# A change to a kernel

A Trainium2 kernel in Tile. Each change is traced through the code before it is run; then its result is given, and at the end why.

## The inputs

From the reference program:

~~~python
D_MODEL = 2048
BATCH = 1
SEQ = 1024
DEPTH = 1
GMLP_CHUNK = 128
GMLP_GROUPS = 4
GMLP_GROUP_DIM = 128
GMLP_WIDTH = GMLP_GROUPS * GMLP_GROUP_DIM
DN_HEADS = 8
DN_HEAD_DIM = 128
DN_WIDTH = DN_HEADS * DN_HEAD_DIM
DN_CONV = 4
DN_CHUNK = 64
XA_HEADS = 4
XA_HEAD_DIM = 128
XA_WIDTH = XA_HEADS * XA_HEAD_DIM
N_MEM = 256
MIX_WIDTH = GMLP_WIDTH + DN_WIDTH + XA_WIDTH
EPS = 1e-6
SEG_WIDTHS = (GMLP_WIDTH, GMLP_WIDTH, GMLP_WIDTH,
              DN_WIDTH, DN_WIDTH, DN_WIDTH, DN_WIDTH, DN_HEADS, DN_HEADS,
              XA_WIDTH, XA_WIDTH)
IN_WIDTH = sum(SEG_WIDTHS)
SPLIT_POINTS = tuple(sum(SEG_WIDTHS[:i + 1]) for i in range(len(SEG_WIDTHS) - 1))
kernel_name = "hybrid_gmlp_gated_deltanet_memxattn_block"
_drawn_inputs = setup_inputs
def setup_inputs(seed: int = 0) -> dict:
    key = jax.random.key(seed)
    ks = jax.random.split(key, 16)
    f32 = jnp.float32
    nrm = lambda k_, shp: jax.random.normal(k_, shp, f32)
    x = nrm(ks[0], (BATCH, SEQ, D_MODEL))
    mem = nrm(ks[1], (BATCH, N_MEM, D_MODEL))
    ln_g = 1.0 + 0.1 * nrm(ks[2], (DEPTH, D_MODEL))
    w_in = nrm(ks[3], (DEPTH, D_MODEL, IN_WIDTH)) * D_MODEL ** -0.5
    gmlp_ln_g = 1.0 + 0.1 * nrm(ks[4], (DEPTH, GMLP_WIDTH))
    gmlp_ln_b = 0.1 * nrm(ks[5], (DEPTH, GMLP_WIDTH))
    gmlp_ws = nrm(ks[6], (DEPTH, GMLP_GROUPS, GMLP_CHUNK, GMLP_CHUNK)) * GMLP_CHUNK ** -0.5
    gmlp_bs = 1.0 + 0.1 * nrm(ks[7], (DEPTH, GMLP_GROUPS, GMLP_CHUNK))
    conv_w = nrm(ks[8], (DEPTH, DN_CONV, 3 * DN_WIDTH)) * DN_CONV ** -0.5
    dn_a_log = jnp.log(jax.random.uniform(ks[9], (DEPTH, DN_HEADS), f32, minval=1.0, maxval=16.0))
    dt = jnp.exp(jax.random.uniform(ks[10], (DEPTH, DN_HEADS), f32,
                                    minval=math.log(1e-3), maxval=math.log(1e-1)))
    dn_dt_bias = dt + jnp.log(-jnp.expm1(-dt))
    dn_norm_g = 1.0 + 0.1 * nrm(ks[11], (DEPTH, DN_HEAD_DIM))
    mem_norm_g = 1.0 + 0.1 * nrm(ks[12], (DEPTH, D_MODEL))
    w_mem_kv = nrm(ks[13], (DEPTH, D_MODEL, 2 * XA_WIDTH)) * D_MODEL ** -0.5
    w_out = nrm(ks[14], (DEPTH, MIX_WIDTH, D_MODEL)) * MIX_WIDTH ** -0.5
    final_g = 1.0 + 0.1 * nrm(ks[15], (D_MODEL,))
    return {"x": x, "mem": mem, "ln_g": ln_g, "w_in": w_in,
            "gmlp_ln_g": gmlp_ln_g, "gmlp_ln_b": gmlp_ln_b, "gmlp_ws": gmlp_ws, "gmlp_bs": gmlp_bs,
            "conv_w": conv_w, "dn_a_log": dn_a_log, "dn_dt_bias": dn_dt_bias, "dn_norm_g": dn_norm_g,
            "mem_norm_g": mem_norm_g, "w_mem_kv": w_mem_kv, "w_out": w_out, "final_g": final_g}
def setup_inputs(seed=0):
    import zlib
    import numpy as np
    out = dict(_drawn_inputs(seed))
    spreads = {}
    factors = {'gmlp_ln_g': 4.471,
     'gmlp_ln_b': 4.129,
     'gmlp_bs': 3.209,
     'mem_norm_g': 8.0,
     'dn_norm_g': 3.029}
    for name, (base, spread) in spreads.items():
        noise = np.random.default_rng([zlib.crc32(name.encode()), seed]).standard_normal(out[name].shape)
        drawn = base * np.exp(spread * noise) if base else spread * noise
        out[name] = __import__('jax').numpy.asarray(drawn.astype(out[name].dtype))
    for name, factor in factors.items():
        out[name] = (out[name] * factor).astype(out[name].dtype)
    return out
~~~

## The kernel

This version passes the check below. Parts that the changes do not touch are left out, as marked.

~~~python
import heapq
import math
from contextlib import ExitStack, contextmanager
import concourse.bass as bass
import concourse.tile as tile
from concourse import mybir
from concourse._compat import with_exitstack
F32 = mybir.dt.float32
F32R = mybir.dt.float32r
AF = mybir.ActivationFunctionType
ALU = mybir.AluOpType
AX = mybir.AxisListType
PSUM = bass.MemoryType.PSUM
DRAM = bass.MemoryType.DRAM
P = 128
D = 2048
KT = D // P
NQ = 4
SEQ = 1024
HT = 512
NT = HT // P
NMEM = 256
GW, DW, XW = 512, 1024, 512
NG, NH, NX = 4, 8, 4
EPS = 1e-6
C_U, C_V, C_Z = 0, GW, 2 * GW
C_Q = 3 * GW
C_K = C_Q + DW
C_DV = C_K + DW
C_DZ = C_DV + DW
C_AB = C_DZ + DW
C_CQ = C_AB + 2 * NH
C_CZ = C_CQ + XW
KP = 4
NEG = -1.0e30
GELU_C = math.sqrt(2.0 / math.pi)
GELU_A = 0.044715
# ... lines 38 to 40 left out
class Engine:
    def __init__(self, plan, eng, ns):
        self.plan, self.eng, self.ns = plan, eng, ns
    def __getattr__(self, name):
        fn = getattr(self.ns, name)
        return lambda *a, **k: self.plan.add(self.eng, name, fn, a, k)
class Plan:
    SEEN = {"pe": 55.0, "act": 35.0, "dve": 35.0, "pool": 78.0, "sp": 60.0}
    SLACK = 600.0
    OVERLAP = {"pe": 0.0, "act": 90.0, "dve": 80.0, "pool": 50.0, "sp": 0.0}
    DMA_RATE = 300.0
    DMA_FIXED = 1600.0
    SWITCH = 300.0
    def __init__(self, nc):
        self.ops = []
        self.seen = {}
        self.heir = {}
        self.users = {}
        self.cls = 5.0
        self.gate = None
        self.bundle = None
        self.pe = Engine(self, "pe", nc.tensor)
        self.act = Engine(self, "act", nc.scalar)
        self.dve = Engine(self, "dve", nc.vector)
        self.pool = Engine(self, "pool", nc.gpsimd)
        self.sp = Engine(self, "sp", nc.sync)
    @contextmanager
    def rank(self, cls):
        old, self.cls = self.cls, cls
        yield
        self.cls = old
    @contextmanager
    def behind(self, op):
        old, self.gate = self.gate, op
        yield
        self.gate = old
    @contextmanager
    def together(self):
        self.bundle = []
        yield
        self.bundle = None
    def region(self, ap):
        name = ap.tensor.name
        step = list(ap.ap)
        if ap.space == PSUM:
            return name, 0, P, 1
        if ap.space == DRAM:
            return name, 0, 1, 1
        p0 = ap.offset // step[0][0]
        lo = ap.offset % step[0][0]
        at = {0}
        for s, n in step[1:-1]:
            at = {b + s * i for b in at for i in range(n)}
        s, n = step[-1]
        mask = 0
        for b in at:
            b0, b1 = (lo + b) >> 5, (lo + b + s * (n - 1)) >> 5
            mask |= ((1 << (b1 - b0 + 1)) - 1) << b0
        return name, p0, p0 + step[0][1], mask
    def add(self, eng, name, fn, args, kw):
        o = Op()
        o.eng, o.fn, o.args, o.kw, o.cls, o.idx = eng, fn, args, kw, self.cls, len(self.ops)
        o.succ, o.n, o.ready = [], 0, 0.0
        outs, ins = [], []
        for i, a in enumerate(args):
            if hasattr(a, "tensor"):
                (outs if i == 0 else ins).append(a)
        for key, a in kw.items():
            if hasattr(a, "tensor"):
                (outs if key in ("out", "accum_out") else ins).append(a)
        self.price(o, name, outs, ins)
        deps = set()
        if self.gate is not None:
            deps.add(self.gate)
        for write, aps in ((False, ins), (True, outs)):
            for ap in aps:
                key, p0, p1, mask = self.region(ap)
                log = self.seen.setdefault(key, [])
                keep = []
                for e in log:
                    q0, q1, m, w, op = e
                    if p0 < q1 and q0 < p1 and mask & m:
                        if (write or w) and op is not o:
                            deps.add(op)
                        if write and p0 <= q0 and q1 <= p1 and not m & ~mask:
                            continue
                    keep.append(e)
                keep.append((p0, p1, mask, write, o))
                self.seen[key] = keep
                if key in self.users:
                    self.users[key].append(o)
                    if write:
                        deps.update(self.users.get(self.heir[key], ()))
        o.lead, o.tail = o, []
        if eng == "pe" and self.bundle is not None:
            if self.bundle:
                o.lead = self.bundle[0]
                o.lead.tail.append(o)
            self.bundle.append(o)
        for d in deps:
            if d.lead is not o.lead and o.lead not in d.succ:
                d.succ.append(o.lead)
                o.lead.n += 1
        self.ops.append(o)
        return o
    def price(self, o, name, outs, ins):
# ... lines 147 to 181 left out
    def issue(self):
        free = dict.fromkeys(self.SEEN, 0.0)
        soon = {e: [] for e in free}
        now = {e: [] for e in free}
        held = {"dve": 0.0, "pool": 0.0}
        dma = 0.0
        for o in self.ops:
            if o.n == 0 and o.lead is o:
                heapq.heappush(soon[o.eng], (0.0, o.idx))
        left = len(self.ops)
        while left:
            best = None
            for e in free:
                if now[e]:
                    t = free[e]
                elif soon[e]:
                    t = max(free[e], soon[e][0][0])
                else:
                    continue
                if best is None or t < best[0]:
                    best = (t, e)
            t, e = best
            while soon[e] and soon[e][0][0] <= t:
                i = heapq.heappop(soon[e])[1]
                heapq.heappush(now[e], (self.ops[i].cls, i))
            head = self.ops[heapq.heappop(now[e])[1]]
            for o in (head, *head.tail):
                t = max(t, free[e])
                o.at = t
                left -= 1
                if o.lock:
                    t = max(t, held["pool" if e == "dve" else "dve"])
                end = t + o.cost
                if o.lock:
                    held[e] = end
                free[e] = end - min(self.OVERLAP[e], 0.5 * o.cost)
                done = end + o.lat
                if o.nbytes:
                    dma = max(dma, end) + o.nbytes / self.DMA_RATE
                    done = dma + self.DMA_FIXED + o.lat
                for s in o.succ:
                    if s.eng != e or o.nbytes:
                        when = done + self.SEEN[s.eng] + (self.SLACK if s.eng == "pe" else 0.0)
                    elif e == "pe":
                        when = free[e]
                    else:
                        when = end + 34.0
                    s.ready = max(s.ready, when)
                    s.n -= 1
                    if s.n == 0:
                        heapq.heappush(soon[s.eng], (s.ready, s.idx))
            if head.tail:
                free[e] += self.SWITCH
        self.ops.sort(key=lambda o: (o.at, o.idx))
        for o in self.ops:
            o.fn(*o.args, **o.kw)
@with_exitstack
def kernel_body(
# ... lines 240 to 254 left out
    w_mem_kv: bass.AP,
    w_out: bass.AP,
    final_g: bass.AP,
    out: bass.AP,
):
    nc = tc.nc
    x, mem, w_in, out = x[0], mem[0], w_in[0], out[0]
    w_mem_kv, w_out, conv_w = w_mem_kv[0], w_out[0], conv_w[0]
    sb = ctx.enter_context(tc.tile_pool(name="sb", bufs=1))
    ps = ctx.enter_context(tc.tile_pool(name="ps", bufs=1, space=PSUM))
    dr = ctx.enter_context(tc.tile_pool(name="dr", bufs=1, space=DRAM))
    R = Plan(nc)
    V, S, G, PE, Q = R.dve, R.act, R.pool, R.pe, R.sp
    rank, behind = R.rank, R.behind
    def C(shape, name, dt=F32):
        return sb.tile(list(shape), dt, name=name, tag=name)[:]
    def DT(shape, name):
        return dr.tile(list(shape), F32, name=name, tag=name)[:]
    class Ring:
        def __init__(self, tag, n, shape, pool=sb, dt=F32):
            self.bufs = [pool.tile(list(shape), dt, name=f"{tag}{i}", tag=f"{tag}{i}")[:] for i in range(n)]
            self.i = 0
        def __call__(self):
            self.i += 1
            return self.bufs[(self.i - 1) % len(self.bufs)]
    class Slots:
        def __init__(self, tag, n, shape):
            self.tag, self.n, self.shape, self.names = tag, n, list(shape), []
        def __call__(self, dt=F32):
            i = len(self.names)
            t = sb.tile(self.shape, dt, name=f"{self.tag}_{i}", tag=self.tag, bufs=self.n)[:]
            self.names.append(t.tensor.name)
            R.users[t.tensor.name] = []
            R.heir[t.tensor.name] = self.names[i - self.n] if i >= self.n else None
            return t
    def bc(ap, n):
        return ap.unsqueeze(ap.ndim).to_broadcast(list(ap.shape) + [n])
    def rep(ap, n):
        return ap.unsqueeze(1).to_broadcast([ap.shape[0], n, ap.shape[1]])
    def tok(ap):
        return ap.rearrange("p (t c) -> p t c", c=P)
    ahq = [C([P, NT, 4, P], f"ahi{q}", F32R) for q in range(NQ)]
    alq = [C([P, NT, 4, P], f"alo{q}", F32R) for q in range(NQ)]
    ahi = [ahq[k // 4][:, :, k % 4] for k in range(KT)]
    alo = [alq[k // 4][:, :, k % 4] for k in range(KT)]
    wraw = Ring("wraw", 2, [P, 2 * HT])
    whi = Ring("whi", 2, [P, 2 * HT], dt=F32R)
    wlo = Ring("wlo", 2, [P, 2 * HT], dt=F32R)
    kvraw = [*wraw.bufs]
    kvhi, kvlo = [*whi.bufs], [*wlo.bufs]
    for r in (wraw, whi, wlo):
        r.bufs = [b[:, i * HT : (i + 1) * HT] for b in r.bufs for i in range(2)]
    whi.bufs.append(C([P, HT], "whi4", F32R))
    wlo.bufs.append(C([P, HT], "wlo4", F32R))
    ring = {t: Slots(t, 4, [P, HT]) for t in ("kT", "qT", "vs", "kd", "ai")}
    ring |= {t: Slots(t, 2, [P, 2 * HT]) for t in ("inv", "gt")}
    ring["ut"] = Ring("ut", 2, [P, 2 * HT])
    ring["zg"] = Ring("zg", 4, [P, HT])
    ring["E"] = Ring("E", 2, [P, HT])
    ring["tn"] = Ring("tn", 4, [P, HT])
    ring["xr"] = Ring("xr", 2, [P, HT + 3])
    ring["hs"] = Ring("hs", 4, [P, 10, NT])
    jk = C([P, HT], "jk")
    small = Ring("small", 8, [P, 8])
    acc = [ps.tile([P, HT], F32, name=f"acc{i}", tag=f"acc{i}")[:] for i in range(4)]
    dnr = Ring("dn", 4, [P, HT], pool=ps)
    turn = {"acc": 0, "tp": 0, "dn": 0}
    def main_bank():
        turn["acc"] += 1
        return acc[turn["acc"] % 2]
    def tpb():
        turn["tp"] += 1
        return acc[2 + turn["tp"] % 2]
    ident, ones, utri, mneg = (C([P, P], n) for n in ("ident", "ones", "utri", "mneg"))
    G.memset(ident, 0.0)
    G.affine_select(out=ident, in_=ident, compare_op=ALU.not_equal, fill=1.0, base=0,
                    pattern=[[-1, P]], channel_multiplier=1)
    G.memset(ones, 1.0)
    mhalf = C([P, 8], "mhalf")
    G.memset(mhalf, -0.5)
    def rsqrt_to(o, a):
        with rank(1):
            G.tensor_tensor(out=o, in0=a, in1=mhalf[:, : a.shape[1]], op=ALU.pow)
    def split_to(hi, lo, src, eng):
        S.copy(hi, src)
        eng.tensor_tensor(out=lo, in0=src, in1=hi, op=ALU.subtract)
    def raw_piece(src, cls=4):
        raw = wraw()
        v = raw if src.ndim == 2 else raw.rearrange("p (k c) -> p k c", k=src.shape[1])
        with rank(cls):
            Q.dma_start(v, src)
        return raw
    def split_piece(raw, eng):
        hi, lo = whi(), wlo()
        with rank(2):
            split_to(hi, lo, raw, eng)
        return hi, lo
    def w_piece(src, eng=None):
        return split_piece(raw_piece(src), eng or V)
    marks = []
    def mm(a, lhs, rhs, start, stop):
        with rank(9):
            return PE.matmul(a, lhs, rhs, start=start, stop=stop)
    def triple(a, l, r, start, stop):
        mm(a, l[0], r[0], start, False)
        mm(a, l[0], r[1], False, False)
        return mm(a, l[1], r[0], False, stop)
# ... lines 362 to 376 left out
    def ahl(k):
        return ahi[k], alo[k]
    def row_scale(xq):
        s = small()
        for c in range(4):
            S.activation(jk, xq[c], AF.Square, accum_out=s[:, c : c + 1])
        V.tensor_reduce(s[:, 4:5], s[:, 0:4], axis=AX.X, op=ALU.add)
        V.tensor_scalar(s[:, 4:5], s[:, 4:5], 1.0 / D, EPS, op0=ALU.mult, op1=ALU.add)
        rsqrt_to(s[:, 5:6], s[:, 4:5])
        return s[:, 5:6]
    def row_tiles(tag):
        if tag in ("inv", "gt", "ut"):
            return [b[:, i * HT : (i + 1) * HT] for b in (ring[tag](), ring[tag]()) for i in range(2)]
        return [ring[tag]() for _ in range(4)]
    gb = [ring["zg"]() for _ in range(4)]
    kvraw += [ring["ut"]() for _ in range(2)]
    mem_rows = [row_tiles("kT"), row_tiles("qT")]
    x_rows = {}
    def load_mem(q):
        for mt in range(2):
            Q.dma_start(mem_rows[mt][q], mem[mt * P : (mt + 1) * P, q * HT : (q + 1) * HT])
    def load_kv(k):
        Q.dma_start(kvraw[k % 4], w_mem_kv[k * P : (k + 1) * P])
    def load_x(tt, tag, after=(None,) * 4):
        x_rows[tt] = row_tiles(tag)
        for c in range(4):
            with behind(after[c] or R.gate):
                Q.dma_start(x_rows[tt][c], x[tt * P : (tt + 1) * P, c * HT : (c + 1) * HT])
# ... lines 405 to 419 left out
    def spare():
        turn["dn"] = 1 - turn["dn"]
        return flip[turn["dn"]]
# ... lines 423 to 427 left out
    def spread_mem(q):
        h, l = (ring[t](F32R).rearrange("p (k n) -> p k n", k=4) for t in ("gt", "inv"))
        for mt in range(2):
            tp = spare()
            for k in range(4):
                PE.transpose(tp[:, k * P : (k + 1) * P], mem_rows[mt][q][:, k * P : (k + 1) * P], ident)
            sl = slice(mt * P, (mt + 1) * P)
            with rank(2):
                split_to(h[:, :, sl], l[:, :, sl], tok(tp), V)
        return h, l
    def spread_gain(c, pt):
        PE.matmul(pt, ones[0:1], gb[c][0:1], start=True, stop=True)
        with rank(3):
            S.copy(gb[c], pt)
    def prep(tt, put, bank):
        xq = x_rows[tt]
        r = row_scale(xq)
        for q in range(NQ):
            V.scalar_tensor_tensor(xq[q], xq[q], r, gb[q], op0=ALU.mult, op1=ALU.mult)
            tp = bank()
            for k in range(4):
                PE.transpose(tp[:, k * P : (k + 1) * P], xq[q][:, k * P : (k + 1) * P], ident)
            put(q, tok(tp))
    def put0(tt):
        def put(q, tp):
            split_to(ahq[q][:, tt], alq[q][:, tt], tp, V)
        return put
# ... lines 455 to 465 left out
        hi, lo = kvhi[k % 2], kvlo[k % 2]
# ... lines 467 to 510 left out
        S.activation(t[0], va[mt], AF.Copy, scale=rm[mt])
        V.scalar_tensor_tensor(t[1], va[mt], rm[mt], t[0], op0=ALU.mult, op1=ALU.subtract)
# ... lines 513 to 522 left out
    R.gate = kvmark[-1]
    G.affine_select(out=utri, in_=ones, compare_op=ALU.is_ge, fill=0.0, base=0,
                    pattern=[[1, P]], channel_multiplier=-1)
    G.memset(mneg, 0.0)
    G.affine_select(out=mneg, in_=mneg, compare_op=ALU.is_ge, fill=NEG, base=0,
                    pattern=[[1, P]], channel_multiplier=-1)
# ... lines 529 to 548 left out
    V.tensor_scalar(col2[:, 8:9], pt[:, 8:9], 0.5, None, op0=ALU.mult)
    abf = ring["E"]()[:, 0 : KT * 16].rearrange("p (k c) -> p k c", c=16)
    Q.dma_start(abf, w_in[:, C_AB : C_AB + 16].rearrange("(k p) c -> p k c", p=P))
    abw = C([P, KT * 32 + 96], "abw", F32R)
    V.tensor_scalar(abw[:, KT * 32 :], ident[:, 0:96], 0.0, None, op0=ALU.mult)
    abv = abw[:, 0 : KT * 32].rearrange("p (k c) -> p k c", c=32)
    S.copy(abv[:, :, 0:16], abf)
    V.tensor_tensor(out=abv[:, :, 16:32], in0=abf, in1=abv[:, :, 0:16], op=ALU.subtract)
    halo = C([P, 24, 3], "halo")
    G.memset(halo, 0.0)
    st = [C([P, P], f"st{h}") for h in range(NH)]
    for h in range(NH):
        G.memset(st[h], 0.0)
    tblk = C([P, 2 * NT, 64], "tblk")
    G.memset(tblk[0:64], 0.0)
    for u in ring["ut"].bufs:
        G.memset(u, 0.0)
    wsT = [C([P, P], f"wsT{g}") for g in range(NG)]
    bt = [C([P, P], f"bt{g}") for g in range(NG)]
    bsb = ring["E"]()
    Q.dma_start(bsb[0:1], gmlp_bs[0:1].rearrange("o g t -> o (g t)"))
    tp = dnr()
    PE.matmul(tp, ones[0:1], bsb[0:1], start=True, stop=True)
    V.tensor_scalar(bsb, tp, 0.25, None, op0=ALU.mult)
    wt = tok(ring["E"]())
    Q.dma_start(wt, gmlp_ws[0].rearrange("g t s -> t g s"))
    tp = dnr()
    for g in range(NG):
        PE.transpose(tp[:, g * P : (g + 1) * P], wt[:, g], ident)
    for g in range(NG):
        V.tensor_tensor(out=wsT[g], in0=tp[:, g * P : (g + 1) * P], in1=utri, op=ALU.mult)
    tp = dnr()
    for g in range(NG):
        sl = slice(g * P, (g + 1) * P)
        PE.matmul(tp[:, sl], ones, wsT[g], start=True, stop=True)
        V.scalar_tensor_tensor(bt[g], tp[:, sl], col2[:, 4 + g : 5 + g], bsb[:, sl], op0=ALU.mult, op1=ALU.add)
    R.gate = None
    mix_d = [[DT([P, HT], f"mixd{h}_{k}") for k in range(KT)] for h in range(2)]
    hT_d = DT([KT, P, HT], "hTd")
    wide = [acc[2], acc[3], acc[0], acc[1]]
    def put1(tt):
        def put(q, tp):
            t = ring["tn"]()
            S.copy(t, tp.rearrange("p t c -> p (t c)"))
            Q.dma_start(hT_d[4 * q : 4 * q + 4, :, tt * P : (tt + 1) * P].rearrange("k p n -> p k n"), tok(t))
        return put
    def refill(src, k, eng, raw=None):
        if raw is None:
            raw = wraw()
        Q.dma_start(raw, src[k])
        split_to(ahi[k], alo[k], tok(raw), eng)
    def wide_banks():
        i = turn["acc"] % 2
        return [acc[2], acc[3], acc[1 - i], acc[i]]
    def half(hf):
        def project(c0):
            return proj(w_in, c0, ahl)
        def store_mix(k, t):
            Q.dma_start(mix_d[hf][k], t)
        def tanh_gate(a, o):
            t = ring["tn"]()
            with rank(1):
                S.activation(t, a, AF.Tanh, scale=0.5)
                V.scalar_tensor_tensor(o, t, 1.0, a, op0=ALU.add, op1=ALU.mult)
        def to_tokens(src):
            tp = tpb()
            for tt in range(NT):
                PE.transpose(tp[:, tt * P : (tt + 1) * P], src[:, tt * P : (tt + 1) * P], ident)
            return tok(tp)
        def gelu2(a, o):
            t = ring["tn"]()
            with rank(1):
                S.copy(o, a)
                S.activation(t, a, AF.Square)
            V.scalar_tensor_tensor(t, t, 1.0 / GELU_A, o, op0=ALU.add, op1=ALU.mult)
            S.activation(t, t, AF.Tanh, scale=GELU_A * GELU_C)
            V.scalar_tensor_tensor(o, t, 1.0, o, op0=ALU.add, op1=ALU.mult)
        vk = [ring[tag]() for tag in ("ai", "ai", "kd", "kd")]
        aa = wide_banks()
        for k in range(KT):
            if hf == 1:
                refill(hT_d, k, V)
            w = w_piece(w_in[k * P : (k + 1) * P, C_V : C_V + GW])
            for tt in (2, 3, 0, 1) if k == KT - 1 else range(NT):
                triple(aa[tt], (ahi[k][:, tt], alo[k][:, tt]), w, k == 0, k == KT - 1)
        for tt in (2, 3, 0, 1):
            gelu2(aa[tt], vk[tt])
        for tt in range(NT):
            s = small()
            V.bn_stats(s[:, 0:6], vk[tt])
            m = small()
            V.bn_aggr(m[:, 0:2], s[:, 0:6])
            V.tensor_scalar(m[:, 1:2], m[:, 1:2], 4.0 * EPS, None, op0=ALU.add)
            rsqrt_to(m[:, 2:3], m[:, 1:2])
            V.tensor_scalar(vk[tt], vk[tt], m[:, 0:1], m[:, 2:3], op0=ALU.subtract, op1=ALU.mult)
        for g in range(NG):
            u = ring["qT"]()
            gelu2(project(C_U + g * P), u)
            if hf == 0:
                with behind(marks[-4]):
                    load_x(NT + g, ("inv", "gt")[g % 2])
                    prep(NT + g, put1(g), tpb)
            z = ring["kT"]()
            tanh_gate(project(C_Z + g * P), z)
            V.tensor_tensor(out=z, in0=z, in1=u, op=ALU.mult)
            d = tpb()
            for tt in range(NT):
                PE.matmul(d[:, tt * P : (tt + 1) * P], vk[tt][:, g * P : (g + 1) * P], wsT[g],
                          start=True, stop=True)
            V.scalar_tensor_tensor(tok(u), tok(d), col2[:, g : g + 1], rep(bt[g], NT), op0=ALU.mult, op1=ALU.add)
            V.tensor_tensor(out=u, in0=u, in1=z, op=ALU.mult)
            store_mix(g, u)
        sm = 1.0 / math.sqrt(P)
        mkT, mv = [], []
        for i in range(NX // 2):
            for j, (tag, to) in enumerate((("gt", mkT), ("inv", mv))):
                t = ring[tag](F32R).rearrange("p (h s m) -> p h s m", h=2, s=2)
                G.dma_start(t, kv_d[j, 2 * i : 2 * i + 2].rearrange("h p s m -> p h s m"))
                to += [t[:, 0], t[:, 1]]
        for h in range(NX):
            cq = [ring["kT"](F32R) for _ in range(2)]
            with rank(1):
                split_to(*cq, project(C_CQ + h * P), V)
            pT = [[ring[tag](F32R) for tag in ("vs", "kd")] for _ in range(2)]
            for t2 in range(2):
                d = tpb()
# ... lines 675 to 696 left out
                for m in range(2):
                    sl = slice(t2 * 2 * P, (t2 + 1) * 2 * P)
                    split_to(pT[m][0][:, sl], pT[m][1][:, sl], tp[:, 2 * m * P : (2 * m + 2) * P], V)
            z = ring["qT"]()
            tanh_gate(project(C_CZ + h * P), z)
            d = tpb()
            for m in range(2):
                sl = slice(m * P, (m + 1) * P)
                PE.matmul(d, mv[h][:, 0, sl], pT[m][0], start=m == 0, stop=False)
                PE.matmul(d, mv[h][:, 0, sl], pT[m][1], start=False, stop=False)
                PE.matmul(d, mv[h][:, 1, sl], pT[m][0], start=False, stop=m == 1)
            V.scalar_tensor_tensor(z, d, 0.5, z, op0=ALU.mult, op1=ALU.mult)
            store_mix(NG + NH + h, z)
        NU = NT * NH
        a = main_bank()
        for k in range(KT):
            wk = abw[:, k * 32 : k * 32 + P]
            mm(a, wk, ahi[k], k == 0, False)
            mm(a, wk, alo[k], False, k == KT - 1)
        ab = ring["tn"]()[0:32]
        with rank(1):
            S.copy(ab, a[0:32])
        sc = C([P, 12, NT, NH], f"sc{hf}") if hf == 0 else scs[0]
        scs.append(sc)
        beta, gg, gc, egl, edk, ngb = (sc[:, i] for i in range(6))
        w0, w1, w2, w3, w4, egc = (sc[:, i] for i in range(6, 12))
        gc_d = DT([NT, NH, P], f"gcd{hf}")
        tp = tpb()
        for tt in range(NT):
# ... lines 726 to 763 left out
        def conv(which, h, o):
# ... lines 765 to 778 left out
            V.scalar_tensor_tensor(o, t, 1.0, o, op0=ALU.add, op1=ALU.mult)
        def sumsq(o, src):
            for tt in range(NT):
                S.activation(jk[:, 0:P], src[:, tt], AF.Square, accum_out=o[:, tt : tt + 1])
        def qk(h, q, k, hs, gt):
            qt = to_tokens(q)
            sumsq(hs[:, 0], qt)
# ... lines 786 to 823 left out
            return kd, ai
        def inverse(gt, n, cls):
            gd = ring["inv"]()[0:32].rearrange("p (a b) -> p a b", b=32)
            gv = gt.rearrange("p h t i -> p (h t) i")
# ... lines 828 to 851 left out
        def levels(gt, tdr, udr):
            NB = 2 * NT
# ... lines 854 to 895 left out
            return ut
        def scan_step(i, h, tt, q, k, kd, hs, ai, u, vs):
            s = st[h]
            sl = slice(tt * P, (tt + 1) * P)
            d0, d1 = dnr.bufs[2 * i], dnr.bufs[2 * i + 1]
            with rank(1):
                PE.matmul(d0[:, 0:P], k[:, sl], s, start=True, stop=True)
                V.scalar_tensor_tensor(r3[i], d0[:, 0:P], ngb[:, tt, h : h + 1], vs[:, tt],
                                       op0=ALU.mult, op1=ALU.add)
                PE.matmul(d1[:, 0:P], u[:, tt], r3[i], start=True, stop=True)
                S.activation(ww[i], d1[:, 0:P], AF.Copy, scale=hs[:, 3, tt : tt + 1])
                PE.matmul(d0[:, 0:P], q[:, sl], s, start=True, stop=False)
                PE.matmul(d1[:, 0:P], kd[:, tt], ww[i], start=True, stop=True)
                V.scalar_tensor_tensor(s, s, egl[:, tt, h : h + 1], d1[:, 0:P], op0=ALU.mult, op1=ALU.add)
                PE.matmul(d0[:, 0:P], ai[:, tt], ww[i], start=False, stop=True)
                S.copy(vs[:, tt], d0[:, 0:P])
        def heads_out(h, hs, ob, z):
            sumsq(hs[:, 5], ob)
            V.reciprocal(hs[:, 6], hs[:, 0])
            V.tensor_scalar(hs[:, 6], hs[:, 6], 1.0 / P, None, op0=ALU.mult)
            V.tensor_tensor(out=hs[:, 7], in0=hs[:, 6], in1=hs[:, 5], op=ALU.mult)
            V.tensor_scalar(hs[:, 7], hs[:, 7], 1.0 / P, EPS, op0=ALU.mult, op1=ALU.add)
            V.tensor_scalar(hs[:, 8], hs[:, 0], float(P), None, op0=ALU.mult)
            V.tensor_tensor(out=hs[:, 8], in0=hs[:, 7], in1=hs[:, 8], op=ALU.mult)
            rsqrt_to(hs[:, 9], hs[:, 8])
            V.tensor_tensor(out=ob, in0=ob, in1=bc(hs[:, 9], P), op=ALU.mult)
            tp = dnr()
            for tt in range(NT):
                PE.transpose(tp[:, tt * P : (tt + 1) * P], ob[:, tt], ident)
            V.scalar_tensor_tensor(z, tp, col2[:, 8:9], z, op0=ALU.mult, op1=ALU.mult)
            store_mix(NG + h, z)
        for p in range(NH // 2):
            hp = (2 * p, 2 * p + 1)
            gt = ring["gt"]().rearrange("p (h t i) -> p h t i", h=2, i=P)
            qs, ks, hss, rest, vss, zs = [], [], [], [], [], []
            for i, h in enumerate(hp):
                q = ring["qT"]()
                conv(0, h, q)
                k = ring["kT"]()
                conv(1, h, k)
                hs = ring["hs"]()
                qs.append(q)
                ks.append(k)
                hss.append(hs)
                rest.append(qk(h, q, k, hs, gt[:, i]))
            inv = inverse(gt, f"{hf}{p}", 8 if p < NH // 2 - 1 else 5)
            for i, h in enumerate(hp):
                v = ring["tn"]()
                conv(2, h, v)
                vs = tok(ring["vs"]())
                V.tensor_tensor(out=vs, in0=to_tokens(v), in1=bc(hss[i][:, 4], P), op=ALU.mult)
                vss.append(vs)
            for i, h in enumerate(hp):
                z = ring["zg"]()
                tanh_gate(project(C_DZ + h * P), z)
                zs.append(z)
            ut = levels(gt, *inv)
            for tt in range(NT):
                for i, h in enumerate(hp):
                    kd, ai = rest[i]
                    scan_step(i, h, tt, qs[i], ks[i], kd, hss[i], ai, ut[:, i], vss[i])
            for i, h in enumerate(hp):
                heads_out(h, hss[i], vss[i], zs[i])
    scs = []
    small4 = [C([P, NT, 2 * NH], "abt")]
    gr = C([NT * NH, P], "gr")
    y1 = C([P, 2 * NT, 32], "y1")
    y2 = C([P, 2 * NT, 64], "y2")
    r3 = [C([P, P], f"r3_{i}") for i in range(2)]
    ww = [C([P, P], f"ww_{i}") for i in range(2)]
    half(0)
    half(1)
    fg = [ring["ai"]() for _ in range(4)]
    for c in range(4):
        Q.dma_start(fg[c], final_g[c * HT : (c + 1) * HT].partition_broadcast(P))
    order = list(range(NG)) + list(range(NG + NH, KT)) + list(range(NG, NG + NH))
    for hf in range(2):
        ys = [[None] * 4 for _ in range(NT)]
        ssy = [small() for _ in range(NT)]
        def finish(tt):
            r = ssy[tt]
            V.scalar_tensor_tensor(r[:, 4:5], r[:, 3:4], 1.0 / D, r[:, 4:5], op0=ALU.mult, op1=ALU.add)
            rsqrt_to(r[:, 5:6], r[:, 4:5])
            r0 = hf * HT + tt * P
            for c in (3, 0, 1, 2):
                y = ys[tt][c]
                to = Q
                if c == 3:
                    V.scalar_tensor_tensor(y, y, r[:, 5:6], fg[c], op0=ALU.mult, op1=ALU.mult)
                elif c < 2:
                    S.activation(y, y, AF.Copy, scale=r[:, 5:6])
                    if hf == 1 and tt >= 2:
                        to = S
                else:
                    V.tensor_scalar(y, y, r[:, 5:6], None, op0=ALU.mult)
                to.dma_start(out[r0 : r0 + P, c * HT : (c + 1) * HT], y)
        for c in range(4):
            cs = slice(c * HT, (c + 1) * HT)
            last = hf == 1 and c == 3
            aa = [dnr() for _ in range(NT)] if 4 * hf + c in (3, 5, 7) else wide_banks()
            def close(tt):
                y = ring[(("kT", "qT"), ("vs", "kd"))[c % 2][tt // 2]]()
                xr = ring["E"]()
                r0 = hf * HT + tt * P
                Q.dma_start(xr, x[r0 : r0 + P, cs])
                with rank(1):
                    V.tensor_tensor(out=y, in0=aa[tt], in1=xr, op=ALU.add)
                S.activation(jk, y, AF.Square, accum_out=ssy[tt][:, c : c + 1])
                if c < 3:
                    G.tensor_tensor(out=y, in0=y, in1=fg[c], op=ALU.mult)
                ys[tt][c] = y
                if c == 2:
                    r = ssy[tt]
                    V.tensor_reduce(r[:, 4:5], r[:, 0:3], axis=AX.X, op=ALU.add)
                    V.tensor_scalar(r[:, 4:5], r[:, 4:5], 1.0 / D, EPS, op0=ALU.mult, op1=ALU.add)
                if c == 3:
                    finish(tt)
            def product(tt, k, i, w):
                sl = slice(tt * P, (tt + 1) * P)
                triple(aa[tt], (ahi[k][:, tt], alo[k][:, tt]), w, i == 0, i == KT - 1)
            held = []
            for i, k in enumerate(order):
                if c == 0:
                    refill(mix_d[hf], k, V, ring["zg"]() if hf else None)
                w = w_piece(w_out[k * P : (k + 1) * P, cs], (G, V)[i % 2] if c else G)
                if last and i >= KT - 4:
                    held.append((k, i, w))
                else:
                    for tt in range(NT):
                        product(tt, k, i, w)
            for tt in range(NT):
                for h in held:
                    product(tt, *h)
                close(tt)
    with tc.manual_schedule():
        R.issue()
_INS = ['x', 'mem', 'ln_g', 'w_in', 'gmlp_ln_g', 'gmlp_ln_b', 'gmlp_ws', 'gmlp_bs', 'conv_w', 'dn_a_log',
        'dn_dt_bias', 'dn_norm_g', 'mem_norm_g', 'w_mem_kv', 'w_out', 'final_g']
_OUTS = [((1, 1024, 2048), 'float32')]
def kernel(**inputs):
    import numpy as _np
    import concourse.bacc as _bacc
    import concourse.tile as _tile
    from concourse import mybir as _mybir
    from concourse.bass_utils import run_bass_kernel_spmd as _run
    nc = _bacc.Bacc("TRN2", target_bir_lowering=False, num_devices=1)
    arrays, args = {}, []
    for name in _INS:
        a = _np.ascontiguousarray(inputs[name])
        arrays[f"in_{name}_dram"] = a
        args.append(nc.dram_tensor(f"in_{name}_dram", a.shape, _mybir.dt.from_np(a.dtype), kind="ExternalInput").ap())
    for i, (shape, dtype) in enumerate(_OUTS):
        dt = _mybir.dt.from_np(_np.dtype(dtype))
        args.append(nc.dram_tensor(f"out_{i}_dram", shape, dt, kind="ExternalOutput").ap())
# ... lines 1050 to 1055 left out
~~~

## The check

Each version is built for the chip and then run in the instruction-level simulator with its race detector on. The run must end, and the outputs must be finite and agree with the reference within bounds. A version can fail by a data race, a semaphore race, a deadlock, NaN or inf, wrong values, a read of memory that it has not written, or a refusal by the build. The simulator fills memory that was never written with NaN and refuses most reads of bytes that still belong to an earlier tile. Tile gives a tile its slot at its first write; tiles of one tag take their slots in the order in which the code first writes them, while other ready work may be reordered; a deadlock over slots is found when the kernel is built.

## Change 1, to the kernel above

~~~diff
--- before.py
+++ after.py
@@ -56,6 +56,7 @@
         self.seen = {}
         self.heir = {}
         self.users = {}
+        self.pieces = set()
         self.cls = 5.0
         self.gate = None
         self.bundle = None
@@ -85,7 +86,7 @@
         if ap.space == PSUM:
             return name, 0, P, 1
         if ap.space == DRAM:
-            return name, 0, 1, 1
+            return name + (f" {ap.offset}" if name in self.pieces else ""), 0, 1, 1
         p0 = ap.offset // step[0][0]
         lo = ap.offset % step[0][0]
         at = {0}
@@ -130,7 +131,7 @@
                 if key in self.users:
                     self.users[key].append(o)
                     if write:
-                        deps.update(self.users.get(self.heir[key], ()))
+                        deps.update(self.users.get(self.heir.get(key), ()))
         o.lead, o.tail = o, []
         if eng == "pe" and self.bundle is not None:
             if self.bundle:
@@ -266,6 +267,7 @@
     R = Plan(nc)
     V, S, G, PE, Q = R.dve, R.act, R.pool, R.pe, R.sp
     rank, behind = R.rank, R.behind
+    R.pieces.add(out.tensor.name)
     def C(shape, name, dt=F32):
         return sb.tile(list(shape), dt, name=name, tag=name)[:]
     def DT(shape, name):
@@ -287,6 +289,11 @@
             R.users[t.tensor.name] = []
             R.heir[t.tensor.name] = self.names[i - self.n] if i >= self.n else None
             return t
+    def heir(old, name, tag):
+        t = sb.tile([P, 4 * HT], F32, name=name, tag=tag)[:]
+        R.users[t.tensor.name] = []
+        R.heir[t.tensor.name] = old.tensor.name
+        return t
     def bc(ap, n):
         return ap.unsqueeze(ap.ndim).to_broadcast(list(ap.shape) + [n])
     def rep(ap, n):
@@ -295,6 +302,8 @@
         return ap.rearrange("p (t c) -> p t c", c=P)
     ahq = [C([P, NT, 4, P], f"ahi{q}", F32R) for q in range(NQ)]
     alq = [C([P, NT, 4, P], f"alo{q}", F32R) for q in range(NQ)]
+    for t in (*ahq, *alq):
+        R.users[t.tensor.name] = []
     ahi = [ahq[k // 4][:, :, k % 4] for k in range(KT)]
     alo = [alq[k // 4][:, :, k % 4] for k in range(KT)]
     wraw = Ring("wraw", 2, [P, 2 * HT])
@@ -561,8 +570,6 @@
         G.memset(st[h], 0.0)
     tblk = C([P, 2 * NT, 64], "tblk")
     G.memset(tblk[0:64], 0.0)
-    for u in ring["ut"].bufs:
-        G.memset(u, 0.0)
     wsT = [C([P, P], f"wsT{g}") for g in range(NG)]
     bt = [C([P, P], f"bt{g}") for g in range(NG)]
     bsb = ring["E"]()
@@ -585,16 +592,48 @@
     R.gate = None
     mix_d = [[DT([P, HT], f"mixd{h}_{k}") for k in range(KT)] for h in range(2)]
     hT_d = DT([KT, P, HT], "hTd")
-    wide = [acc[2], acc[3], acc[0], acc[1]]
+    set1 = list(range(NG)) + list(range(NG + NH, KT))
+    set2 = list(range(NG, NG + NH))
+    t_d = [[[DT([P, 2 * HT], f"td{c}_{j}_{i}") for i in range(2)] for j in range(NH)] for c in range(2)]
+    s13_d = [DT([P, 2 * HT], f"s13d{j}") for j in range(NH)]
+    s2_d = [DT([P, HT], f"s2d{j}") for j in range(NH)]
+    s4_d = [DT([P, HT], f"s4d{j}") for j in range(NH)]
+    left, right = slice(0, HT), slice(HT, 2 * HT)
+    def weight_sums(c, j):
+        u, v = ring["ut"](), ring["ut"]()
+        cs = slice(2 * c * HT, (2 * c + 2) * HT)
+        with rank(6):
+            Q.dma_start(u, w_out[set1[j] * P : (set1[j] + 1) * P, cs])
+            Q.dma_start(v, w_out[set2[j] * P : (set2[j] + 1) * P, cs])
+            G.tensor_tensor(out=u[:, left], in0=u[:, right], in1=u[:, left], op=ALU.subtract)
+            G.tensor_tensor(out=u[:, right], in0=v[:, right], in1=u[:, right], op=ALU.subtract)
+            G.tensor_tensor(out=v[:, right], in0=v[:, right], in1=u[:, left], op=ALU.subtract)
+            G.tensor_tensor(out=v[:, left], in0=v[:, left], in1=v[:, right], op=ALU.subtract)
+            Q.dma_start(t_d[c][j][0], u)
+            Q.dma_start(t_d[c][j][1], v)
+    def mix_sums(j, u):
+        if set1[j] not in (2, 3):
+            a, b, c = (ring["tn"]() for _ in range(3))
+        else:
+            ab, c = ring["inv"](), ring["inv"]()[:, left]
+            a, b = ab[:, left], ab[:, right]
+        with rank(6):
+            Q.dma_start(a, mix_d[0][set1[j]])
+            Q.dma_start(b, mix_d[0][set2[j]])
+            G.tensor_tensor(out=b, in0=a, in1=b, op=ALU.add)
+            G.tensor_tensor(out=c, in0=b, in1=u, op=ALU.subtract)
+            G.tensor_tensor(out=a, in0=u, in1=a, op=ALU.subtract)
+            Q.dma_start(s13_d[j][:, right], b)
+            Q.dma_start(s2_d[j], c)
+            Q.dma_start(s13_d[j][:, left], a)
     def put1(tt):
         def put(q, tp):
             t = ring["tn"]()
             S.copy(t, tp.rearrange("p t c -> p (t c)"))
             Q.dma_start(hT_d[4 * q : 4 * q + 4, :, tt * P : (tt + 1) * P].rearrange("k p n -> p k n"), tok(t))
         return put
-    def refill(src, k, eng, raw=None):
-        if raw is None:
-            raw = wraw()
+    def refill(src, k, eng):
+        raw = wraw()
         Q.dma_start(raw, src[k])
         split_to(ahi[k], alo[k], tok(raw), eng)
     def wide_banks():
@@ -629,6 +668,8 @@
             if hf == 1:
                 refill(hT_d, k, V)
             w = w_piece(w_in[k * P : (k + 1) * P, C_V : C_V + GW])
+            if hf == 0 and k % 4 == 3:
+                weight_sums(0, k // 4)
             for tt in (2, 3, 0, 1) if k == KT - 1 else range(NT):
                 triple(aa[tt], (ahi[k][:, tt], alo[k][:, tt]), w, k == 0, k == KT - 1)
         for tt in (2, 3, 0, 1):
@@ -641,7 +682,14 @@
             V.tensor_scalar(m[:, 1:2], m[:, 1:2], 4.0 * EPS, None, op0=ALU.add)
             rsqrt_to(m[:, 2:3], m[:, 1:2])
             V.tensor_scalar(vk[tt], vk[tt], m[:, 0:1], m[:, 2:3], op0=ALU.subtract, op1=ALU.mult)
-        for g in range(NG):
+        late = []
+        if hf == 1:
+            for g in range(NG // 2, NG):
+                v_d = DT([P, NT, P], f"vd{g}")
+                for tt in range(NT):
+                    Q.dma_start(v_d[:, tt], vk[tt][:, g * P : (g + 1) * P])
+                late.append(v_d)
+        def gmlp(g):
             u = ring["qT"]()
             gelu2(project(C_U + g * P), u)
             if hf == 0:
@@ -651,13 +699,25 @@
             z = ring["kT"]()
             tanh_gate(project(C_Z + g * P), z)
             V.tensor_tensor(out=z, in0=z, in1=u, op=ALU.mult)
+            if hf == 1 and g >= NG // 2:
+                vg = tok(ring["E"]())
+                Q.dma_start(vg, late[g - NG // 2])
+                vg = [vg[:, tt] for tt in range(NT)]
+            else:
+                vg = [vk[tt][:, g * P : (g + 1) * P] for tt in range(NT)]
             d = tpb()
             for tt in range(NT):
-                PE.matmul(d[:, tt * P : (tt + 1) * P], vk[tt][:, g * P : (g + 1) * P], wsT[g],
-                          start=True, stop=True)
+                PE.matmul(d[:, tt * P : (tt + 1) * P], vg[tt], wsT[g], start=True, stop=True)
             V.scalar_tensor_tensor(tok(u), tok(d), col2[:, g : g + 1], rep(bt[g], NT), op0=ALU.mult, op1=ALU.add)
             V.tensor_tensor(out=u, in0=u, in1=z, op=ALU.mult)
             store_mix(g, u)
+            if hf == 0:
+                for i in range(2):
+                    weight_sums((2 * g + i + 4) // 8, (2 * g + i + 4) % 8)
+            else:
+                mix_sums(g, u)
+        for g in range(NG if hf == 0 else NG // 2):
+            gmlp(g)
         sm = 1.0 / math.sqrt(P)
         mkT, mv = [], []
         for i in range(NX // 2):
@@ -707,6 +767,12 @@
                 PE.matmul(d, mv[h][:, 1, sl], pT[m][0], start=False, stop=m == 1)
             V.scalar_tensor_tensor(z, d, 0.5, z, op0=ALU.mult, op1=ALU.mult)
             store_mix(NG + NH + h, z)
+            if hf == 0:
+                weight_sums(1, 4 + h)
+            else:
+                mix_sums(NG + h, z)
+        for u in ring["ut"].bufs:
+            G.memset(u, 0.0)
         NU = NT * NH
         a = main_bank()
         for k in range(KT):
@@ -924,6 +990,11 @@
                 PE.transpose(tp[:, tt * P : (tt + 1) * P], ob[:, tt], ident)
             V.scalar_tensor_tensor(z, tp, col2[:, 8:9], z, op0=ALU.mult, op1=ALU.mult)
             store_mix(NG + h, z)
+            if hf == 1:
+                t = ob.rearrange("p t c -> p (t c)")
+                Q.dma_start(t, s2_d[h])
+                G.tensor_tensor(out=t, in0=z, in1=t, op=ALU.subtract)
+                Q.dma_start(s4_d[h], t)
         for p in range(NH // 2):
             hp = (2 * p, 2 * p + 1)
             gt = ring["gt"]().rearrange("p (h t i) -> p h t i", h=2, i=P)
@@ -956,6 +1027,9 @@
                     scan_step(i, h, tt, qs[i], ks[i], kd, hss[i], ai, ut[:, i], vss[i])
             for i, h in enumerate(hp):
                 heads_out(h, hss[i], vss[i], zs[i])
+        if hf == 1:
+            for g in range(NG // 2, NG):
+                gmlp(g)
     scs = []
     small4 = [C([P, NT, 2 * NH], "abt")]
     gr = C([NT * NH, P], "gr")
@@ -965,68 +1039,135 @@
     ww = [C([P, P], f"ww_{i}") for i in range(2)]
     half(0)
     half(1)
-    fg = [ring["ai"]() for _ in range(4)]
+    fg = [ring["zg"]() for _ in range(4)]
     for c in range(4):
         Q.dma_start(fg[c], final_g[c * HT : (c + 1) * HT].partition_broadcast(P))
-    order = list(range(NG)) + list(range(NG + NH, KT)) + list(range(NG, NG + NH))
-    for hf in range(2):
-        ys = [[None] * 4 for _ in range(NT)]
-        ssy = [small() for _ in range(NT)]
-        def finish(tt):
-            r = ssy[tt]
-            V.scalar_tensor_tensor(r[:, 4:5], r[:, 3:4], 1.0 / D, r[:, 4:5], op0=ALU.mult, op1=ALU.add)
-            rsqrt_to(r[:, 5:6], r[:, 4:5])
-            r0 = hf * HT + tt * P
-            for c in (3, 0, 1, 2):
-                y = ys[tt][c]
-                to = Q
-                if c == 3:
-                    V.scalar_tensor_tensor(y, y, r[:, 5:6], fg[c], op0=ALU.mult, op1=ALU.mult)
-                elif c < 2:
-                    S.activation(y, y, AF.Copy, scale=r[:, 5:6])
-                    if hf == 1 and tt >= 2:
-                        to = S
+    araw = Ring("", 0, None)
+    old = ring["gt"]()
+    araw.bufs = [ring["ai"](), ring["ai"](), old[:, left], old[:, right]]
+    ah8, al8 = Ring("", 0, None), Ring("", 0, None)
+    for r, ts in ((ah8, ahq[0:2]), (al8, alq[0:2])):
+        r.bufs = [t.rearrange("p t k c -> p (t k c)")[:, i * HT : (i + 1) * HT] for t in ts for i in range(4)]
+    xin = Ring("", 0, None)
+    xin.bufs = ring["E"].bufs + ring["tn"].bufs
+    ssy = [[small() for _ in range(NT)] for _ in range(2)]
+    ys = [[[None] * 4 for _ in range(NT)] for _ in range(2)]
+    def form(src):
+        raw = araw()
+        Q.dma_start(raw, src)
+        hi, lo = ah8(), al8()
+        with rank(2):
+            split_to(hi, lo, raw, V)
+        return hi, lo
+    def close(half_, t):
+        r, r0 = ssy[half_][t], half_ * HT + t * P
+        if half_ == 0:
+            V.tensor_reduce(r[:, 4:5], r[:, 0:4], axis=AX.X, op=ALU.add)
+            V.tensor_scalar(r[:, 4:5], r[:, 4:5], 1.0 / D, EPS, op0=ALU.mult, op1=ALU.add)
+        else:
+            V.scalar_tensor_tensor(r[:, 4:5], r[:, 2:3], 1.0 / D, r[:, 4:5], op0=ALU.mult, op1=ALU.add)
+        rsqrt_to(r[:, 5:6], r[:, 4:5])
+        for c in (2, 0, 1, 3):
+            y = ys[half_][t][c]
+            to = Q
+            if half_ == 0 or c == 2:
+                V.scalar_tensor_tensor(y, y, r[:, 5:6], fg[c], op0=ALU.mult, op1=ALU.mult)
+            elif c == 3:
+                V.tensor_scalar(y, y, r[:, 5:6], None, op0=ALU.mult)
+            else:
+                S.activation(y, y, AF.Copy, scale=r[:, 5:6])
+                if t >= 2:
+                    to = S
+            to.dma_start(out[r0 : r0 + P, c * HT : (c + 1) * HT], y)
+    order = [j for j in range(NH) if set1[j] not in (2, 3)] + [set1.index(2), set1.index(3)]
+    def wo(i, c):
+        return w_out[i * P : (i + 1) * P, c * HT : (c + 1) * HT]
+    def add(o, a, b):
+        with rank(1):
+            V.tensor_tensor(out=o, in0=a, in1=b, op=ALU.add)
+    def add_x(half_, t, c, a=None):
+        y, r0 = ys[half_][t][c], half_ * HT + t * P
+        xt = xin()
+        Q.dma_start(xt, x[r0 : r0 + P, c * HT : (c + 1) * HT])
+        add(y, y if a is None else a, xt)
+    def square(half_, t, c):
+        S.activation(jk, ys[half_][t][c], AF.Square, accum_out=ssy[half_][t][:, c : c + 1])
+    banks = [wide_banks(), [dnr() for _ in range(NT)]]
+    for cp in range(2):
+        c1, c2 = 2 * cp, 2 * cp + 1
+        if cp == 0:
+            slots = []
+            for i, (o, tag) in enumerate(((ahq[2], "ahi2"), (ahq[3], "ahi3"), (alq[2], "alo2"), (alq[3], "alo3"))):
+                t = heir(o, f"y{i}", tag)
+                slots += [t[:, k * HT : (k + 1) * HT] for k in range(4)]
+        else:
+            slots = [ring[tag]() for tag in ("kT", "qT", "vs", "kd") for _ in range(4)]
+        y = {k: slots[4 * i : 4 * i + 4] for i, k in enumerate(("11", "12", "22", "21"))}
+        for t in range(NT):
+            ys[1][t][c1], ys[1][t][c2], ys[0][t][c2], ys[0][t][c1] = (y[k][t] for k in ("11", "12", "22", "21"))
+        def take1(t, a):
+            add_x(1, t, c1, a)
+            with rank(1):
+                S.copy(y["12"][t], a)
+        def take6(t, a):
+            add(y["12"][t], a, y["12"][t])
+        def take7(t, a):
+            add(y["22"][t], a, y["12"][t])
+            add_x(1, t, c2)
+        def take4(t, a):
+            add(y["21"][t], a, y["22"][t])
+            add_x(0, t, c2)
+            add_x(0, t, c1)
+            square(0, t, c1)
+        def take5(t, a):
+            add(y["22"][t], a, y["22"][t])
+            add(y["12"][t], a, y["12"][t])
+            square(0, t, c2)
+            if cp == 1:
+                close(0, t)
+        def take3(t, a):
+            add(y["12"][t], a, y["12"][t])
+            square(1, t, c2)
+            G.tensor_tensor(out=y["12"][t], in0=y["12"][t], in1=fg[c2], op=ALU.mult)
+            if cp == 1:
+                r = ssy[1][t]
+                V.tensor_tensor(out=r[:, 0:1], in0=r[:, 0:1], in1=r[:, 1:2], op=ALU.add)
+                V.tensor_tensor(out=r[:, 0:1], in0=r[:, 0:1], in1=r[:, 3:4], op=ALU.add)
+                V.tensor_scalar(r[:, 4:5], r[:, 0:1], 1.0 / D, EPS, op0=ALU.mult, op1=ALU.add)
+        def take2(t, a):
+            add(y["11"][t], a, y["11"][t])
+            square(1, t, c1)
+            if cp == 0:
+                G.tensor_tensor(out=y["11"][t], in0=y["11"][t], in1=fg[c1], op=ALU.mult)
+            else:
+                close(1, t)
+        products = (
+            (take1, lambda j: mix_d[1][set1[j]], lambda j: wo(set1[j], c1)),
+            (take6, lambda j: s2_d[j], lambda j: t_d[cp][j][1][:, right]),
+            (take7, lambda j: s13_d[j][:, left], lambda j: t_d[cp][j][0][:, right]),
+            (take4, lambda j: mix_d[0][set2[j]], lambda j: t_d[cp][j][1][:, left]),
+            (take5, lambda j: s13_d[j][:, right], lambda j: t_d[cp][j][0][:, left]),
+            (take3, lambda j: s4_d[j], lambda j: wo(set2[j], c2)),
+            (take2, lambda j: mix_d[1][set2[j]], lambda j: wo(set2[j], c1)),
+        )
+        for n, (take, left_of, right_of) in enumerate(products):
+            bank = banks[0] if cp == 0 and n < 5 else banks[(n + cp) % 2]
+            last = cp == 1 and n == 6
+            def product(t, i, a, w):
+                sl = slice(t * P, (t + 1) * P)
+                triple(bank[t], (a[0][:, sl], a[1][:, sl]), w, i == 0, i == NH - 1)
+            held = []
+            for i, j in enumerate(order):
+                a, w = form(left_of(j)), w_piece(right_of(j))
+                if last and i >= NH - 4:
+                    held.append((i, a, w))
                 else:
-                    V.tensor_scalar(y, y, r[:, 5:6], None, op0=ALU.mult)
-                to.dma_start(out[r0 : r0 + P, c * HT : (c + 1) * HT], y)
-        for c in range(4):
-            cs = slice(c * HT, (c + 1) * HT)
-            last = hf == 1 and c == 3
-            aa = [dnr() for _ in range(NT)] if 4 * hf + c in (3, 5, 7) else wide_banks()
-            def close(tt):
-                y = ring[(("kT", "qT"), ("vs", "kd"))[c % 2][tt // 2]]()
-                xr = ring["E"]()
-                r0 = hf * HT + tt * P
-                Q.dma_start(xr, x[r0 : r0 + P, cs])
-                with rank(1):
-                    V.tensor_tensor(out=y, in0=aa[tt], in1=xr, op=ALU.add)
-                S.activation(jk, y, AF.Square, accum_out=ssy[tt][:, c : c + 1])
-                if c < 3:
-                    G.tensor_tensor(out=y, in0=y, in1=fg[c], op=ALU.mult)
-                ys[tt][c] = y
-                if c == 2:
-                    r = ssy[tt]
-                    V.tensor_reduce(r[:, 4:5], r[:, 0:3], axis=AX.X, op=ALU.add)
-                    V.tensor_scalar(r[:, 4:5], r[:, 4:5], 1.0 / D, EPS, op0=ALU.mult, op1=ALU.add)
-                if c == 3:
-                    finish(tt)
-            def product(tt, k, i, w):
-                sl = slice(tt * P, (tt + 1) * P)
-                triple(aa[tt], (ahi[k][:, tt], alo[k][:, tt]), w, i == 0, i == KT - 1)
-            held = []
-            for i, k in enumerate(order):
-                if c == 0:
-                    refill(mix_d[hf], k, V, ring["zg"]() if hf else None)
-                w = w_piece(w_out[k * P : (k + 1) * P, cs], (G, V)[i % 2] if c else G)
-                if last and i >= KT - 4:
-                    held.append((k, i, w))
-                else:
-                    for tt in range(NT):
-                        product(tt, k, i, w)
-            for tt in range(NT):
+                    for t in range(NT):
+                        product(t, i, a, w)
+            for t in range(NT):
                 for h in held:
-                    product(tt, *h)
-                close(tt)
+                    product(t, *h)
+                take(t, bank[t])
     with tc.manual_schedule():
         R.issue()
 _INS = ['x', 'mem', 'ln_g', 'w_in', 'gmlp_ln_g', 'gmlp_ln_b', 'gmlp_ws', 'gmlp_bs', 'conv_w', 'dn_a_log',
~~~

### Trace

1. The diff in order.
 - `self.pieces`, `region`: the log key of `out` becomes name plus offset.
 - `self.heir.get(key)`: tolerates a name with no heir.
 - `heir(...)`: new tiles on tags ahi2, ahi3, alo2, alo3. `ahq` and `alq` get user lists.
 - The `ut` memset leaves the set-up and goes into `half`, after the cross-attention heads.
 - `weight_sums`, `mix_sums`: new DRAM tiles t_d, s13_d, s2_d, s4_d, using rings ut, tn and inv.
 - `refill` loses its `raw` argument.
 - GMLP: `gmlp(g)`. In half 1, groups 2 and 3 move behind the delta-net pairs and take `vk` through the DRAM tiles `vd2`, `vd3` and ring E.
 - `heads_out` in half 1: reads `s2_d[h]`, writes `s4_d[h]`.
 - The output projection is replaced by seven products per column pair.

2. Does the seven-product algebra hold? Write A1, A2 for half 0 on set1 and set2, A3, A4 for half 1, and B11, B12, B21, B22 for `w_out`.
 - `weight_sums` leaves u.left = B12-B11, u.right = B22-B12, v.right = B22-B12+B11, v.left = B21-v.right.
 - `mix_sums` leaves S1 = A1+A2 (s13 right), S2 = S1-A3, S3 = A3-A1 (s13 left). `heads_out` is meant to leave S4 = A4-S2.
 - take1 gives P1 = A3·B11. take6 adds S2·v.right, so y12 = U2. take7 gives y22 = U2+S3·u.right = U3.
 - take4 gives y21 = U3+A2·v.left, which is half 0, c1. take5 adds S1·u.left to y22 (half 0, c2) and to y12. take3 adds S4·B22 to y12 (half 1, c2). take2 completes y11 (half 1, c1).
 - These are Winograd's identities with the two row halves exchanged, and `ys[1][t][c1], ys[1][t][c2], ys[0][t][c2], ys[0][t][c1]` follows that order. Each quadrant receives x once. The formulas are right, provided each sum exists when it is read.

3. Do the sums of squares agree? Half 0 reduces columns 0 to 3 after take5 of cp 1, when all four are written. Half 1 adds columns 0, 1 and 3 in take3, and column 2 in `close` through `r[:, 2:3]`. `fg` is applied once for each c: by Pool for 0, 1, 3 and in `close` for 2. This is consistent.

4. Are all the weight sums written, and is `ut` zero when `levels` needs it? Half 0 calls (0,0) to (0,3) at k = 3, 7, 11, 15. Then `(2 * g + i + 4)` runs 4 to 11, giving (0,4) to (0,7) and (1,0) to (1,3). The heads give (1,4) to (1,7). That is sixteen calls, all before `for u in ring["ut"].bufs:` with its memset, and the memset precedes `levels`. The region log orders these overlapping accesses. Nothing is missing.

5. Do the heir tiles take their slots safely? `heir(o, "y1", "ahi3")` asks for 4·512 fp32 elements, 8192 bytes per partition, the size of `[P, NT, 4, P]`. Its first write depends on every user of `ahq[3]` recorded so far, and the tail uses only `ahq[0:2]` and `alq[0:2]`. The names "y1" and "y2" are also used by `y1 = C([P, 2 * NT, 32], "y1")`. If the names stay equal, the log only gains dependencies that were not needed. Whether the builder minds the repeat is not shown, and no verdict rests on it.

6. Is the moved group input safe? For g = 2 and 3, `Q.dma_start(v_d[:, tt], ...)` runs four times over `vk` after its normalisation. All eight transfers precede `Q.dma_start(vg, late[g - NG // 2])` in the code, and the log keys a DRAM tile as a whole, so the read waits on them. The write to `vd2`, `vd3` comes first.

7. Who writes `s2_d[j]`, and when? The writer is `Q.dma_start(s2_d[j], c)` in `mix_sums`, which half 1 alone calls.
 - `for g in range(NG if hf == 0 else NG // 2):` gives g = 0, 1, so `s2_d[0]` and `s2_d[1]` are written.
 - The cross-attention loop calls `mix_sums(NG + h, z)` for h = 0 to 3, so `s2_d[4]` to `s2_d[7]` are written.
 - `s2_d[2]` and `s2_d[3]` come from `mix_sums(g, u)` inside `gmlp(2)` and `gmlp(3)`.
 The last two calls stand in `if hf == 1: for g in range(NG // 2, NG): gmlp(g)`, placed after the whole loop `for p in range(NH // 2):`.

8. Who reads them? In half 1, `heads_out` runs `Q.dma_start(t, s2_d[h])` for h = 0 to 7.
 - p = 0: h = 0 and 1, written in step 7.
 - p = 1: h = 2 and 3. At this point in the code no write to `s2_d[2]` or `s2_d[3]` has been added.
 - p = 3: h = 6 and 7, written by the cross-attention heads.

9. Could the schedule repair this by putting the write first? `Plan.add` records accesses in code order. When `Q.dma_start(t, s2_d[2])` is added, `self.seen` has no entry for that tensor, so no writer is a dependency. When `Q.dma_start(s2_d[2], c)` is added later, `(write or w)` is true against the earlier read, and `deps.add(op)` makes the write wait for the read. The heap in `issue` respects this, so every schedule reads first. `DT` makes each tile separately in pool `dr`, and half 0 makes no `mix_sums` call, so no earlier pass has filled it.

10. What follows from the read? The DRAM tile has no written bytes. If the read were let through, NaN would enter `t`, then `G.tensor_tensor(out=t, in0=z, in1=t, op=ALU.subtract)` and `s4_d[2]`, which take3 multiplies into half 1's columns. The read itself is met before any of that.

11. Remaining places. The transposes of `ob` precede the overwrite of `t` and are in the log, so that reuse is ordered. `small` has eight buffers and `ssy` takes eight. `xin` rotates over E and tn tiles whose earlier users are logged. The banks of `banks[(n + cp) % 2]` switch between acc and dn, and cp 0 with n < 5 stays on acc, ordered through the log. The partly left-out `conv`, `inverse`, `levels`, `proj` and `price` decide none of this.

12. Weighing: one certain fault stands, on every schedule. Heads 2 and 3 of half 1 read `s2_d[2]` and `s2_d[3]` before `gmlp(2)` and `gmlp(3)` write them, and the planner fixes that order. The forecast is a refused read of never-written memory; NaN in the output would be the later form of the same fault.

Verdict before the run: it reads memory that it has not written, or goes out of bounds (chance of passing: 4 in 100).

### Result

The version produced NaN or inf.

~~~text
NonfiniteError: s2d2_264 has 65536 nan elements, 100%
~~~

## Trying a fix

Steps 7 to 9 found this fault: `s2d2_264` is `s2_d[2]`, and its 65536 NaN elements are its whole 128 by 512. `s2_d[3]` shares it. The repair must form both differences after `gmlp(g)`, from the head output kept in `mix_d[1][set2[j]]`.

~~~diff
--- before.py
+++ after.py
@@ -627,4 +627,8 @@
             Q.dma_start(s2_d[j], c)
             Q.dma_start(s13_d[j][:, left], a)
+            if set1[j] in (2, 3):
+                Q.dma_start(b, mix_d[1][set2[j]])
+                G.tensor_tensor(out=c, in0=b, in1=c, op=ALU.subtract)
+                Q.dma_start(s4_d[j], c)
     def put1(tt):
         def put(q, tp):
@@ -991,5 +995,5 @@
             V.scalar_tensor_tensor(z, tp, col2[:, 8:9], z, op0=ALU.mult, op1=ALU.mult)
             store_mix(NG + h, z)
-            if hf == 1:
+            if hf == 1 and set1[h] not in (2, 3):
                 t = ob.rearrange("p t c -> p (t c)")
                 Q.dma_start(t, s2_d[h])
~~~

Heads 2 and 3 no longer read `s2_d`. The late `mix_sums` computes A4 - S2 after `heads_out` has stored A4, and take3 reads `s4_d` later still. Reusing `b` and `c` needs no space; the log orders the new load behind the store of `b`, and the subtraction behind the store of `c`. The remaining risk is a second fault in the slots or in the long tail of seven products, which the NaN hid. Chance of passing: 85 in 100.

The patched version passed the check.

The pass confirms the cause and the patch together; neither hunk was run alone, and no chip was used. It cures the fault: S4 for heads 2 and 3 is now formed from real sums. It gives up forming them in `heads_out` and adds two reloads from `mix_d[1]`. That the repair must work "from the head output kept in `mix_d[1][set2[j]]`" is too strong: with `gmlp(2)` and `gmlp(3)` placed before pair 1, `heads_out` could form both differences from `z`, since the writes of `s2_d` would then come first.

## Why change 1 failed

The rule comes from the code: `Plan.add` orders accesses to a DRAM tile as they are written down, so it can delay a late producer but cannot bring it ahead of an earlier reader. Before the change no such sums existed, and the output projection read the stored mix rows only after both halves. A chip would be harmed too (not run): it would subtract whatever DRAM held there, and take3 would carry that into half 1's second columns.

The trace in hindsight. The cause was right, but the predicted form was not. Steps 7 to 9 decided it, and they hold.

Step 12 missed the form in "a refused read of never-written memory": the run reported that read by the tile's NaN content. The message names the tile that the DMA reads, not `t` or `s4_d[2]`, so it does not show that the NaN went further, as step 10 supposed for a read that is let through.

Step 3 is false in "by Pool for 0, 1, 3 and in `close` for 2" as a statement of both halves: it holds for half 1, while in half 0 `close` applies `fg` to all four.

The counts of sixteen `weight_sums` calls, 8192 bytes and eight transfers hold. The patched version keeps the names and heirs of step 5 and the banks of step 11, and its pass settles them for the simulator only.

To carry over. When a block that writes a buffer is moved later in the code, list for each index its writer and its first reader in program order; a planner that logs accesses in code order will hold the late write behind the early read.
